# Splitting the prompt depthwise convolution between the Vector engine and the tensor engine

A Trainium2 kernel in raw Bass, reviewed for correctness before it was run.

## The reference

~~~python
import jax, jax.numpy as jnp
from jax import lax
import numpy as np
D_MODEL = 1024
BATCH = 1
SEQ = 1024
DEPTH = 1
DEC_BATCH = 8
DEC_SEQ = 1
PAST_LEN = 8192
PAGE_SIZE = 128
HEAD_DIM = 64
D_MIX = D_MODEL
N_Q_HEADS = 8
N_KV_HEADS = 2
Q_PER_KV = N_Q_HEADS // N_KV_HEADS
D_ATTN = N_Q_HEADS * HEAD_DIM
D_KV = N_KV_HEADS * HEAD_DIM
D_CONV = D_MIX - D_ATTN
WINDOW = 128
ATT_BLOCK = 128
CONV_WIDTH = 31
CONV_STATE = CONV_WIDTH - 1
D_IN = D_ATTN + 2 * D_KV + 2 * D_CONV
N_KEYS = 128
N_EXPERTS = N_KEYS * N_KEYS
PEER_HEADS = 8
PEER_TOPK = 16
D_KEY = 256
D_HALF = D_KEY // 2
PEER_CHUNK = 256
D_PLE = 256
EPS = 1e-6
NEG = -1e30
kernel_name = 'hymba_conformer_swa_peer_step'
def rmsnorm(x, g):
    xf = x.astype(jnp.float32)
    y = xf * lax.rsqrt(jnp.mean(xf * xf, axis=-1, keepdims=True) + EPS)
    return (y * g.astype(jnp.float32)).astype(x.dtype)
def layernorm(x, g, b):
    xf = x.astype(jnp.float32)
    mu = jnp.mean(xf, axis=-1, keepdims=True)
    xc = xf - mu
    y = xc * lax.rsqrt(jnp.mean(xc * xc, axis=-1, keepdims=True) + EPS)
    return (y * g.astype(jnp.float32) + b.astype(jnp.float32)).astype(x.dtype)
def alibi_slopes():
    s = np.array([2.0 ** (-8.0 * (h + 1) / N_Q_HEADS) for h in range(N_Q_HEADS)], np.float32)
    return jnp.asarray(s).reshape(N_KV_HEADS, Q_PER_KV, 1, 1)
def mixer_inputs(h, w_in, q_gain, k_gain):
    z = h @ w_in
    lead = h.shape[:-1]
    o1, o2, o3, o4 = D_ATTN, D_ATTN + D_KV, D_ATTN + 2 * D_KV, D_ATTN + 2 * D_KV + D_CONV
    q = rmsnorm(z[..., :o1].reshape(*lead, N_Q_HEADS, HEAD_DIM), q_gain)
    k = rmsnorm(z[..., o1:o2].reshape(*lead, N_KV_HEADS, HEAD_DIM), k_gain)
    v = z[..., o2:o3].reshape(*lead, N_KV_HEADS, HEAD_DIM)
    glu = z[..., o3:o4] * jax.nn.sigmoid(z[..., o4:])
    return q, k, v, glu
def sink_attention(q, k, v, sinks, dist, valid):
    s = jnp.einsum('...qhgd,...khd->...hgqk', q, k).astype(jnp.float32) * (HEAD_DIM ** -0.5)
    s = s - alibi_slopes() * dist.astype(jnp.float32)
    s = jnp.where(valid, s, NEG)
    sink = sinks.astype(jnp.float32).reshape(N_KV_HEADS, Q_PER_KV, 1, 1)
    m = jnp.maximum(jnp.max(s, axis=-1, keepdims=True), sink)
    e = jnp.exp(s - m)
    probs = e / (jnp.sum(e, axis=-1, keepdims=True) + jnp.exp(sink - m))
    return jnp.einsum('...hgqk,...khd->...qhgd', probs.astype(v.dtype), v)
def prompt_window_attention(q, k, v, sinks):
    B, S = q.shape[0], q.shape[1]
    nb = S // ATT_BLOCK
    qb = q.reshape(B, nb, ATT_BLOCK, N_KV_HEADS, Q_PER_KV, HEAD_DIM)
    kb = k.reshape(B, nb, ATT_BLOCK, N_KV_HEADS, HEAD_DIM)
    vb = v.reshape(B, nb, ATT_BLOCK, N_KV_HEADS, HEAD_DIM)
    prev = lambda t: jnp.concatenate([jnp.zeros_like(t[:, :1]), t[:, :-1]], axis=1)
    kk = jnp.concatenate([prev(kb), kb], axis=2)
    vv = jnp.concatenate([prev(vb), vb], axis=2)
    i = jnp.arange(ATT_BLOCK)[:, None]
    j = jnp.arange(2 * ATT_BLOCK)[None, :]
    dist = ATT_BLOCK + i - j
    band = (dist >= 0) & (dist <= WINDOW)
    has_prev = (jnp.arange(nb)[:, None, None] > 0) | (j >= ATT_BLOCK)[None]
    valid = (band[None] & has_prev)[:, None, None]
    out = sink_attention(qb, kk, vv, sinks, dist, valid)
    return out.reshape(B, S, D_ATTN)
def sample_window_attention(q, k, v, ck, cv, sinks):
    DB, T = q.shape[0], q.shape[1]
    kk = jnp.concatenate([ck, k], axis=1)
    vv = jnp.concatenate([cv, v], axis=1)
    qs = q.reshape(DB, T, N_KV_HEADS, Q_PER_KV, HEAD_DIM)
    i = jnp.arange(T)[:, None]
    j = jnp.arange(WINDOW + T)[None, :]
    dist = WINDOW + i - j
    valid = (dist >= 0) & (dist <= WINDOW)
    out = sink_attention(qs, kk, vv, sinks, dist, valid)
    return out.reshape(DB, T, D_ATTN), kk[:, -WINDOW:], vv[:, -WINDOW:]
def conv_branch(glu_hist, dw_w, dw_b, ln_g, ln_b):
    y = lax.conv_general_dilated(glu_hist, dw_w[:, None, :], window_strides=(1,), padding='VALID',
                                 dimension_numbers=('NWC', 'WIO', 'NWC'), feature_group_count=D_CONV)
    y = layernorm(y + dw_b, ln_g, ln_b)
    return jax.nn.silu(y)
def peer(h, w_pq, sub_keys, u_tab, v_tab):
    lead = h.shape[:-1]
    flat = h.reshape(-1, D_MODEL)
    n = flat.shape[0]
    pad = (-n) % PEER_CHUNK
    chunks = jnp.pad(flat, ((0, pad), (0, 0))).reshape(-1, PEER_CHUNK, D_MODEL)
    def one(xc):
        q = (xc @ w_pq).reshape(PEER_CHUNK, PEER_HEADS, 2, D_HALF)
        s = jnp.einsum('nhpd,pkd->nhpk', q, sub_keys).astype(jnp.float32)
        s1, i1 = lax.top_k(s[:, :, 0], PEER_TOPK)
        s2, i2 = lax.top_k(s[:, :, 1], PEER_TOPK)
        cand = (s1[..., :, None] + s2[..., None, :]).reshape(PEER_CHUNK, PEER_HEADS, PEER_TOPK * PEER_TOPK)
        cid = (i1[..., :, None] * N_KEYS + i2[..., None, :]).reshape(PEER_CHUNK, PEER_HEADS, PEER_TOPK * PEER_TOPK)
        top_s, pos = lax.top_k(cand, PEER_TOPK)
        eid = jnp.take_along_axis(cid, pos, axis=-1)
        g = jax.nn.softmax(top_s, axis=-1)
        act = jax.nn.gelu(jnp.einsum('nhkd,nd->nhk', u_tab[eid], xc).astype(jnp.float32), approximate=False)
        w = (g * act).astype(xc.dtype)
        return jnp.einsum('nhk,nhkd->nd', w, v_tab[eid])
    out = lax.map(one, chunks).reshape(-1, D_MODEL)[:n]
    return out.reshape(*lead, D_MODEL)
def finish(x, mixed, p, w_out, norm_ffn, peer_wq, peer_sub_keys, peer_u, peer_v, norm_ple, w_ple_proj, w_ple_gate):
    x = x + mixed @ w_out
    x = x + peer(rmsnorm(x, norm_ffn), peer_wq, peer_sub_keys, peer_u, peer_v)
    gate = jax.nn.sigmoid(rmsnorm(x, norm_ple) @ w_ple_gate)
    return x + (p @ w_ple_proj) * gate
def setup_inputs(seed: int = 0) -> dict:
    key = jax.random.key(seed)
    ks = jax.random.split(key, 26)
    nrm = lambda k, shape, s: s * jax.random.normal(k, shape, jnp.float32)
    L = DEPTH
    return {
        'x_prompt': nrm(ks[0], (BATCH, SEQ, D_MODEL), 1.0),
        'x_sample': nrm(ks[1], (DEC_BATCH, DEC_SEQ, D_MODEL), 1.0),
        'cache_k': nrm(ks[2], (L, DEC_BATCH, WINDOW, N_KV_HEADS, HEAD_DIM), 1.0),
        'cache_v': nrm(ks[3], (L, DEC_BATCH, WINDOW, N_KV_HEADS, HEAD_DIM), 1.0),
        'state_conv': nrm(ks[4], (L, DEC_BATCH, CONV_STATE, D_CONV), 0.5),
        'p_prompt': nrm(ks[5], (L, BATCH, SEQ, D_PLE), 1.0),
        'p_sample': nrm(ks[6], (L, DEC_BATCH, DEC_SEQ, D_PLE), 1.0),
        'norm_mix': 1.0 + nrm(ks[7], (L, D_MODEL), 0.01),
        'w_in': nrm(ks[8], (L, D_MODEL, D_IN), D_MODEL ** -0.5),
        'q_gain': 1.0 + nrm(ks[9], (L, HEAD_DIM), 0.01),
        'k_gain': 1.0 + nrm(ks[10], (L, HEAD_DIM), 0.01),
        'attn_sinks': nrm(ks[11], (L, N_Q_HEADS), 0.5),
        'conv_dw_w': nrm(ks[12], (L, CONV_WIDTH, D_CONV), CONV_WIDTH ** -0.5),
        'conv_dw_b': nrm(ks[13], (L, D_CONV), 0.01),
        'conv_ln_g': 1.0 + nrm(ks[14], (L, D_CONV), 0.01),
        'conv_ln_b': nrm(ks[15], (L, D_CONV), 0.01),
        'w_out': nrm(ks[16], (L, D_MIX, D_MODEL), D_MIX ** -0.5),
        'norm_ffn': 1.0 + nrm(ks[17], (L, D_MODEL), 0.01),
        'peer_wq': nrm(ks[18], (L, D_MODEL, PEER_HEADS * D_KEY), D_MODEL ** -0.5),
        'peer_sub_keys': nrm(ks[19], (L, 2, N_KEYS, D_HALF), D_HALF ** -0.5),
        'peer_u': nrm(ks[20], (L, N_EXPERTS, D_MODEL), D_MODEL ** -0.5),
        'peer_v': nrm(ks[21], (L, N_EXPERTS, D_MODEL), PEER_HEADS ** -0.5),
        'norm_ple': 1.0 + nrm(ks[22], (L, D_MODEL), 0.01),
        'w_ple_proj': nrm(ks[23], (L, D_PLE, D_MODEL), D_PLE ** -0.5),
        'w_ple_gate': nrm(ks[24], (L, D_MODEL, D_MODEL), D_MODEL ** -0.5),
    }
def reference(x_prompt, x_sample, cache_k, cache_v, state_conv, p_prompt, p_sample,
              norm_mix, w_in, q_gain, k_gain, attn_sinks, conv_dw_w, conv_dw_b, conv_ln_g, conv_ln_b,
              w_out, norm_ffn, peer_wq, peer_sub_keys, peer_u, peer_v, norm_ple, w_ple_proj, w_ple_gate):
    xp, xs = x_prompt, x_sample
    nk_p, nv_p, nc_p, nk_s, nv_s, nc_s = [], [], [], [], [], []
    for i in range(DEPTH):
        h = rmsnorm(xp, norm_mix[i])
        q, k, v, glu = mixer_inputs(h, w_in[i], q_gain[i], k_gain[i])
        att = prompt_window_attention(q, k, v, attn_sinks[i])
        conv_in = jnp.concatenate([jnp.zeros((glu.shape[0], CONV_STATE, D_CONV), glu.dtype), glu], axis=1)
        cvo = conv_branch(conv_in, conv_dw_w[i], conv_dw_b[i], conv_ln_g[i], conv_ln_b[i])
        mixed = jnp.concatenate([att, cvo], axis=-1)
        nk_p.append(k[:, -WINDOW:])
        nv_p.append(v[:, -WINDOW:])
        nc_p.append(conv_in[:, -CONV_STATE:])
        xp = finish(xp, mixed, p_prompt[i], w_out[i], norm_ffn[i], peer_wq[i], peer_sub_keys[i],
                    peer_u[i], peer_v[i], norm_ple[i], w_ple_proj[i], w_ple_gate[i])
        h = rmsnorm(xs, norm_mix[i])
        q, k, v, glu = mixer_inputs(h, w_in[i], q_gain[i], k_gain[i])
        att, kw, vw = sample_window_attention(q, k, v, cache_k[i], cache_v[i], attn_sinks[i])
        conv_in = jnp.concatenate([state_conv[i], glu], axis=1)
        cvo = conv_branch(conv_in, conv_dw_w[i], conv_dw_b[i], conv_ln_g[i], conv_ln_b[i])
        mixed = jnp.concatenate([att, cvo], axis=-1)
        nk_s.append(kw)
        nv_s.append(vw)
        nc_s.append(conv_in[:, -CONV_STATE:])
        xs = finish(xs, mixed, p_sample[i], w_out[i], norm_ffn[i], peer_wq[i], peer_sub_keys[i],
                    peer_u[i], peer_v[i], norm_ple[i], w_ple_proj[i], w_ple_gate[i])
    return (xp, xs, jnp.stack(nk_p), jnp.stack(nv_p), jnp.stack(nc_p), jnp.stack(nk_s), jnp.stack(nv_s), jnp.stack(nc_s))
_drawn_inputs = setup_inputs
def setup_inputs(seed=0):
    import zlib
    import numpy as np
    out = dict(_drawn_inputs(seed))
    spreads = {}
    factors = {'norm_mix': 4.67,
     'q_gain': 8.0,
     'k_gain': 5.15,
     'conv_dw_b': 3.571,
     'conv_ln_g': 21.601,
     'conv_ln_b': 18.775,
     'norm_ffn': 12.784,
     'norm_ple': 200.0,
     'attn_sinks': 33.562}
    for name, (base, spread) in spreads.items():
        noise = np.random.default_rng([zlib.crc32(name.encode()), seed]).standard_normal(out[name].shape)
        drawn = base * np.exp(spread * noise) if base else spread * noise
        out[name] = __import__('jax').numpy.asarray(drawn.astype(out[name].dtype))
    for name, factor in factors.items():
        out[name] = (out[name] * factor).astype(out[name].dtype)
    return out
~~~

## The kernel before

This version passed the check below.

Parts that the change does not touch are left out, as marked.

~~~python
import concourse.bass as bass
from concourse import mybir
from contextlib import ExitStack
F32 = mybir.dt.float32
U32 = mybir.dt.uint32
ALU = mybir.AluOpType
ACT = mybir.ActivationFunctionType
AX = mybir.AxisListType
P = 128
D = 1024
KD = D // P
SEQ = 1024
NT = SEQ // P
NB = 8
HEADS, KV, HD = 8, 2, 64
GROUP = HEADS // KV
QW, KW = HEADS * HD, KV * HD
CONV = D - QW
CT = CONV // P
TAPS = 31
HIST = TAPS - 1
DIN = QW + 2 * KW + 2 * CONV
ZK, ZV, ZA, ZG = QW, QW + KW, QW + 2 * KW, QW + 2 * KW + CONV
WIN = 2 * P
SKEYS = P + 1
EPS = 1e-6
NEG = -1e30
AHEAD = 42136
ARENA = 52900
BANK = 512
PH = 8
TOPK = 16
NKEY = 128
CHOICES = PH * TOPK
DPLE = 256
RING = 8
PAIRS = CHOICES // (2 * RING)
PE_PAIRS = 2
PE_SLOTS = 5
DVE_SLOTS = RING - PE_SLOTS
PARTS = 4
DIAGS = 2
PE_FIRST = PE_PAIRS * 2 * RING
MIXED_TURNS = 2 * (PAIRS - PE_PAIRS)
PE_STEPS = PE_FIRST + MIXED_TURNS * PE_SLOTS
DVE_STEPS = MIXED_TURNS * DVE_SLOTS
class Chain:
    def __init__(self, eng, sem, base=0):
        self.eng, self.sem, self.base, self.n = eng, sem, base, 0
    def link(self, ins):
        self.n += 1
        ins.then_inc(self.sem, 1)
        self.eng.wait_ge(self.sem, self.base + self.n)
def carve(arena, start):
    at = [start]
    def take(*shape):
# ... lines 57 to 65 left out
        return view
    take.at = at
    return take
def over_partitions(vector, n):
    return vector.partition_broadcast(n)
def hymba_step(nc, x_prompt, x_sample, cache_k, cache_v, state_conv, p_prompt, p_sample, norm_mix, w_in,
# ... lines 72 to 75 left out
    with ExitStack() as ctx:
        def sb(name, shape, dt=F32):
            return ctx.enter_context(nc.sbuf_tensor(name, shape, dt))
        ident = sb("ident", [P, P])
        eps = sb("eps", [P, 1])
        norm_cols = sb("norm_cols", [P, 2, KD])
        arena = sb("arena", [P, ARENA])
        ahead = carve(arena, 0)
        wq_main = ahead(KD - 1, 2 * PH * P)
        main_end = ahead.at[0]
        ahead.at[0] = AHEAD
        ranking = dict(
            wq_main=wq_main,
            wq_last=ahead(2 * PH * P),
            xq=ahead(D),
            gain=ahead(D),
            key_rows=ahead(2, P),
            keysT=ahead(2, NKEY),
            hT=ahead(KD, P),
            q_cand=ahead(2 * PH, P),
            scores=ahead(2 * PH, NKEY),
            current=ahead(CHOICES).bitcast(U32),
            small=ahead(8))
        for name in ("wq_in", "rank_rows_in", "xq_landed", "xq_rms", "hn_ready", "hnT_ready", "hT_copied", "keysT_ready",
                     "keysT_copied", "act_rank_step", "dve_rank_step"):
            ranking[name] = ctx.enter_context(nc.semaphore(name))
        x1 = nc.dram_tensor("x1", (NT + 1, P, D), F32, kind="Internal").ap()
        mixer(nc, ident, eps, norm_cols, arena, x1, x_prompt, x_sample, cache_k[0], cache_v[0], state_conv[0],
              norm_mix, w_in[0], q_gain, k_gain, attn_sinks, conv_dw_w[0], conv_dw_b, conv_ln_g, conv_ln_b,
              w_out[0], norm_ple, new_k_prompt, new_v_prompt, new_conv_prompt, new_k_sample, new_v_sample,
              new_conv_sample, ranking, norm_ffn, peer_wq[0], peer_sub_keys[0])
        experts(nc, ident, eps, norm_cols, arena, main_end, ahead.at[0], x1, p_prompt[0], p_sample[0],
                peer_u[0], peer_v[0], w_ple_proj[0], w_ple_gate[0], ranking, y_prompt, y_sample)
def mixer(nc, ident, eps, norm_cols, arena, x1, x_prompt, x_sample, cache_k, cache_v, state_conv, norm_mix, w_in,
          q_gain, k_gain, attn_sinks, conv_dw_w, conv_dw_b, conv_ln_g, conv_ln_b, w_out, norm_ple,
# ... lines 111 to 114 left out
    with ExitStack() as ctx:
        def sem(name):
            return ctx.enter_context(nc.semaphore(name))
        ZB = ctx.enter_context(nc.psum_tensor("ZB", [P, 4 * BANK], F32))
        TB = ctx.enter_context(nc.psum_tensor("TB", [P, 4 * BANK], F32))
        take = carve(arena, 0)
        win_w = take(KD, DIN)
        wout_w = take(KD, D)
# ... lines 123 to 160 left out
        st_rows = probs.rearrange("p a b -> p (a b)")[:, 0:2 * CONV].rearrange("p (g c) -> p g c", g=2)
        hist = hT.rearrange("p a b -> p (a b)")[:, 0:CT * NB * TAPS].rearrange("p (c b j) -> p c b j", c=CT, b=NB)
        prod = squares[:, 0:CT * NB * TAPS].rearrange("p (c b j) -> p c b j", c=CT, b=NB)
        assert take.at[0] <= ARENA, take.at[0]
        s_qT = TB[:, 0:QW].rearrange("p (i t) -> p i t", t=P)
        ssq, rms, rstd = stat[:, 0:1], stat[:, 1:2], stat[:, 2:3]
# ... lines 167 to 170 left out
        bn6, mv, rms_c, rstd_c, dsink = more[:, 16:22], more[:, 22:24], more[:, 24:25], more[:, 25:26], more[:, 26:34]
        assert take.at[0] <= AHEAD, take.at[0]
        const_made, const_in, out_w_in = sem("const_made"), sem("const_in"), sem("w_out_in")
        win_in = [sem(f"w_in_in{k}") for k in range(KD)]
        rows_in, cols_T, cols_made = sem("const_rows_in"), sem("const_cols_T"), sem("const_cols_made")
        window_cleared = sem("window_cleared")
        x_landed, res_landed, x1_stored = sem("x_landed"), sem("x_res_landed"), sem("x1_stored")
        squared, xn_ready, xT_ready, hT_ready, z_ready = (sem(n) for n in ("x_squared", "xn_ready", "xT_ready", "hT_ready", "z_ready"))
        qk_squared, qk_summed, qk_rms, sig_ready = sem("qk_squared"), sem("qk_summed"), sem("qk_rms_ready"), sem("gate_ready")
        v_ready = sem("v_ready")
        qk_ready, glu_ready, qkT_ready, gluT_ready = sem("qk_ready"), sem("glu_ready"), sem("qkT_ready"), sem("gluT_ready")
        qk_copied, s_ready, m_ready, bias_set, e_ready = sem("qk_copied"), sem("scores_ready"), sem("max_ready"), sem("bias_set"), sem("exp_ready")
        p_ready, pT_ready, pT_copied, att_ready, att_copied = sem("probs_ready"), sem("probsT_ready"), sem("probsT_copied"), sem("att_ready"), sem("att_copied")
        conv_done, c_ready, cvar_ready, crms_ready = sem("conv_done"), sem("conv_tok_ready"), sem("conv_var_ready"), sem("conv_rms_ready")
        ln_ready, lnT_ready, cy_ready, mix_ready, o_ready, x1_ready = (sem(n) for n in ("ln_ready", "lnT_ready", "conv_affine_ready", "mixed_ready", "w_out_ready", "x1_ready"))
        tail_stored, samples_in, outs_stored, copied_over = sem("prompt_tail_stored"), sem("samples_in"), sem("outs_stored"), sem("caches_copied")
        sbias_in, kT_ready, kT_copied, stT_ready, hist_ready = sem("sbias_in"), sem("cacheT_ready"), sem("cacheT_copied"), sem("stateT_ready"), sem("hist_ready")
        zero_stored = sem("x1_pad_stored")
        act_step, dve_step, act_on, dve_on, pool_on = sem("act_step"), sem("dve_step"), sem("act_on"), sem("dve_on"), sem("pool_on")
        kT_new, bias_out = sem("new_key_copied"), sem("bias_row_stored")
        bias_row = nc.dram_tensor("bias_row", (1, HEADS, SKEYS), F32, kind="Internal").ap()
        gluT_copied = sem("gluT_copied")
        zero_ready, new_glu_taken = sem("zeros_ready"), sem("new_glu_taken")
        s_probs = qT.rearrange("p i t -> p (i t)")[0:HEADS * NB, 0:SKEYS]
        s_probsT = qT.rearrange("p i t -> p (i t)")[:, 256:256 + HEADS * NB]
        pool_step = sem("pool_step")
        def hold(eng, carrier, s, value):
            eng.wait_ge(s, value)
            eng.sem_inc(carrier, 1)
        block = ctx.enter_context(nc.Block())
        @block.sync
        def _(sp):
            def load_x(t):
                sp.wait_ge(xn_ready, t)
                sp.dma_start(x_in, x_prompt[0, bass.ds(t * P, P), :]).then_inc(x_landed, 16)
            sp.dma_start(x_in, x_prompt[0, 0:P, :]).then_inc(x_landed, 16)
            sp.dma_start(chan_rows[0:TAPS, :], conv_dw_w).then_inc(rows_in, 16)
            sp.dma_start(chan_rows[TAPS:TAPS + 1, :], conv_dw_b).then_inc(rows_in, 16)
            sp.dma_start(chan_rows[TAPS + 1:TAPS + 2, :], conv_ln_g).then_inc(rows_in, 16)
            sp.dma_start(chan_rows[TAPS + 2:TAPS + 3, :], conv_ln_b).then_inc(rows_in, 16)
            sp.dma_start(norm_rows[0:KD, :], norm_mix[0].rearrange("(k p) -> k p", p=P)).then_inc(rows_in, 16)
            sp.dma_start(norm_rows[KD:2 * KD, :], norm_ple[0].rearrange("(k p) -> k p", p=P)).then_inc(rows_in, 16)
# ... lines 213 to 289 left out
        def _(pool):
# ... lines 291 to 296 left out
            nc.gpsimd.memset(vwin[:, 0, :], 0.0).then_inc(window_cleared, 1)
            nc.gpsimd.memset(gluT[:, :, 0:HIST], 0.0).then_inc(window_cleared, 1)
            steps.link(nc.gpsimd.iota(probs[:, 0, :], [[-1, WIN]], base=P, channel_multiplier=1,
                                      allow_small_or_imprecise_dtypes=True))
# ... lines 301 to 323 left out
        A_FIRST, A_STEPS = 2, 11
        @block.scalar
        def _(act):
            def x_norm(t, R, steps):
                hold(act, act_on, x_landed, (t + 1) * 16)
                steps.link(nc.scalar.activation(squares[0:R, :], x_in[0:R, :], ACT.Square, accum_out=ssq[0:R, :]))
                nc.scalar.activation(rms[0:R, :], ssq[0:R, :], ACT.Sqrt, bias=eps[0:R, :], scale=1.0 / D).then_inc(squared, 1)
            def evacuate(t, R):
                act.wait_ge(z_ready, t + 1)
                nc.scalar.activation(squares[0:R, 0:QW + KW], ZB[0:R, 0:QW + KW], ACT.Square).then_inc(qk_squared, 1)
                if R == NB:
                    act.wait_ge(tail_stored, 48)
                nc.scalar.activation(vwin[0:R, 1, :], ZB[0:R, ZV:ZV + KW], ACT.Copy).then_inc(v_ready, 1)
                act.wait_ge(qk_summed, t + 1)
                nc.scalar.activation(rms10[0:R, :], ss10[0:R, :], ACT.Sqrt, bias=eps[0:R, :], scale=1.0 / HD).then_inc(qk_rms, 1)
            def gate_sigmoid(t, R):
                nc.scalar.activation(gate[0:R, :], ZB[0:R, ZG:ZG + CONV], ACT.Sigmoid).then_inc(sig_ready, 1)
# ... lines 341 to 351 left out
            act.wait_ge(cols_T, 1)
            nc.scalar.activation(chan[:, :, :], TB[:, 0:CT * P].rearrange("p (c j) -> p c j", c=CT)[:, :, 0:TAPS + 3], ACT.Copy).then_inc(cols_made, 1)
            nc.scalar.activation(norm_cols[:, :, :], TB[:, BANK:BANK + 2 * KD].rearrange("p (a k) -> p a k", a=2), ACT.Copy).then_inc(cols_made, 1)
            def heads_copy(t):
                act.wait_ge(qkT_ready, t + 1)
                nc.scalar.activation(qT[:, :, :], TB[:, 0:QW].rearrange("p (i t) -> p i t", t=P), ACT.Copy)
                nc.scalar.activation(kwin[:, P:WIN], TB[:, QW:QW + P], ACT.Copy).then_inc(qk_copied, 1)
            def prompt_tile(t, next_rows, norm_rows):
                steps = Chain(act, act_step, t * A_STEPS + A_FIRST)
# ... lines 361 to 367 left out
                act.wait_ge(pT_ready, t + 1)
                nc.scalar.activation(probsT[:, :, :], TB[:, :].rearrange("p (a b) -> p a b", b=P), ACT.Copy).then_inc(pT_copied, 1)
                act.wait_ge(att_ready, t + 1)
                nc.scalar.activation(mixedT[:, 0:GROUP, :], TB[:, 0:QW].rearrange("p (i t) -> p i t", t=P), ACT.Copy).then_inc(att_copied, 1)
                steps.link(nc.scalar.activation(kwin[:, 0:P], kwin[:, P:WIN], ACT.Copy))
                steps.link(nc.scalar.activation(vwin[:, 0, :], vwin[:, 1, :], ACT.Copy))
                evacuate(t + 1, next_rows)
                conv_rms(t, P)
                gate_sigmoid(t + 1, next_rows)
                conv_affine(t, P)
                if norm_rows:
                    heads_copy(t + 1)
                assert steps.n == (A_STEPS if norm_rows else A_STEPS - 1), steps.n
            steps = Chain(act, act_step)
            act.wait_ge(const_made, 2)
            x_norm(0, P, steps)
            act.wait_ge(window_cleared, 3)
            evacuate(0, P)
            gate_sigmoid(0, P)
            heads_copy(0)
            x_norm(1, P, steps)
            assert steps.n == A_FIRST, steps.n
            with act.Fori(0, NT - 2) as t:
                prompt_tile(t, P, P)
            prompt_tile(NT - 2, P, NB)
            prompt_tile(NT - 1, NB, 0)
            t, R, rows = NT, NB, HEADS * NB
            steps = Chain(act, act_step, t * A_STEPS + A_FIRST - 1)
            act.wait_ge(gluT_ready, t + 1)
            nc.scalar.activation(hist[:, :, :, HIST], ZB[:, 0:CT * P].rearrange("p (c k) -> p c k", c=CT)[:, :, 0:NB],
                                 ACT.Copy).then_inc(new_glu_taken, 1)
            act.wait_ge(qkT_ready, t + 1)
            act.wait_ge(const_made, 4)
            for kv in range(KV):
                half = slice(kv * HD, (kv + 1) * HD)
                nc.scalar.activation(q_blocks[half, :].rearrange("p (b s) -> p b s", s=72)[:, :, kv * GROUP:(kv + 1) * GROUP],
                                     s_qT[half, :, 0:NB].rearrange("p i b -> p b i"), ACT.Copy)
            act.wait_ge(sbias_in, NB * 16)
            nc.scalar.activation(keysT[:, :, P], TB[:, QW:QW + NB], ACT.Copy).then_inc(kT_new, 1)
            act.wait_ge(kT_ready, 1)
            nc.scalar.activation(keysT[:, :, 0:P], ZB[:, 0:NB * P].rearrange("p (b k) -> p b k", k=P), ACT.Copy).then_inc(kT_copied, 1)
            act.wait_ge(stT_ready, 1)
            for g in range(2):
                last = nc.scalar.activation(hist[:, :, 4 * g:4 * g + 4, 0:HIST],
                                            TB[:, 2 * BANK + g * CT * P:2 * BANK + (g + 1) * CT * P].rearrange("p (c k) -> p c k", c=CT)
                                            [:, :, 0:4 * HIST].rearrange("p c (b j) -> p c b j", j=HIST), ACT.Copy)
            last.then_inc(hist_ready, 1)
            act.wait_ge(m_ready, t + 1)
            steps.link(nc.scalar.activation(s_probs, s_probs, ACT.Exp, bias=ntop[0:rows, 0:1], accum_out=den[0:rows, 0:1]))
            nc.scalar.activation(esink[0:rows, 0:1], dsink[0:rows, 0:1], ACT.Exp).then_inc(e_ready, 1)
            act.wait_ge(pT_ready, t + 1)
            nc.scalar.activation(s_probsT, TB[:, BANK:BANK + rows], ACT.Copy)
            nc.scalar.activation(new_T[0:NB, 0:rows], TB[0:NB, 2 * BANK:2 * BANK + rows], ACT.Copy).then_inc(pT_copied, 1)
            act.wait_ge(att_ready, t + 1)
            for kv in range(KV):
                half = slice(kv * HD, (kv + 1) * HD)
                last = nc.scalar.activation(mixedT[half, 0:GROUP, 0:NB],
                                            TB[half, 3 * BANK:3 * BANK + rows].rearrange("p (b h) -> p h b", h=HEADS)
                                            [:, kv * GROUP:(kv + 1) * GROUP, :], ACT.Copy)
            last.then_inc(att_copied, 1)
            conv_rms(t, R)
            conv_affine(t, R)
            act.wait_ge(ranking["xq_landed"], 16)
            Chain(act, ranking["act_rank_step"]).link(nc.scalar.activation(
                ranking["q_cand"].rearrange("p a b -> p (a b)")[:, 0:D], xq, ACT.Square, accum_out=small[:, 0:1]))
            nc.scalar.activation(small[:, 1:2], small[:, 0:1], ACT.Sqrt, bias=eps[:, :], scale=1.0 / D).then_inc(ranking["xq_rms"], 1)
            act.wait_ge(ranking["hnT_ready"], 1)
            nc.scalar.activation(ranking["hT"], TB[:, 0:D].rearrange("p (k t) -> p k t", t=P), ACT.Copy).then_inc(ranking["hT_copied"], 1)
            act.wait_ge(ranking["keysT_ready"], 1)
            nc.scalar.activation(ranking["keysT"], TB[:, 3 * BANK:3 * BANK + 2 * P].rearrange("p (s k) -> p s k", s=2),
                                 ACT.Copy).then_inc(ranking["keysT_copied"], 1)
        FIRST_TAPS, EARLY_TAPS = 7, 7
        D_FIRST, D_STEPS = 4 + FIRST_TAPS, 42
        TT = nc.vector.tensor_tensor
        @block.vector
        def _(dve):
            def x_norm(t, R, steps):
                dve.wait_ge(squared, t + 1)
                steps.link(nc.vector.reciprocal(rstd[0:R, :], rms[0:R, :]))
                nc.vector.tensor_scalar(xn[0:R, :], x_in[0:R, :], rstd[0:R, :], None, ALU.mult).then_inc(xn_ready, 1)
            def x_gain(t, R):
                dve.wait_ge(xT_ready, t + 1)
                TT(hT[:, :, 0:R], ZB[:, 0:D].rearrange("p (k t) -> p k t", k=KD)[:, :, 0:R],
                   norm_cols[:, 0, :].unsqueeze(2).to_broadcast([P, KD, R]), ALU.mult).then_inc(hT_ready, 1)
            def qk_sums(t, R):
                dve.wait_ge(qk_squared, t + 1)
                nc.vector.tensor_reduce(ss10[0:R, :], squares[0:R, 0:QW + KW].rearrange("p (h d) -> p h d", d=HD), AX.X,
                                        ALU.add).then_inc(qk_summed, 1)
# ... lines 456 to 488 left out
            def residual(t, R, bank=2):
                dve.wait_ge(o_ready, t + 1)
                dve.wait_ge(res_landed, (t + 1) * 16)
                TT(x_res[0:R, :], ZB[0:R, bank * BANK:(bank + 2) * BANK], x_res[0:R, :], ALU.add).then_inc(x1_ready, 1)
            def conv_tap(j):
                for c in range(CT):
                    src, w = gluT[:, c, j:j + P], chan[:, c, j:j + 1]
                    if j == 0:
                        last = nc.vector.tensor_scalar(acc[:, c, :], src, w, chan[:, c, TAPS:TAPS + 1], ALU.mult, ALU.add)
                    else:
                        last = nc.vector.scalar_tensor_tensor(out=acc[:, c, :], in0=src, scalar=w, in1=acc[:, c, :],
                                                              op0=ALU.mult, op1=ALU.add)
                return last
            def first_taps(t, steps):
                dve.wait_ge(gluT_copied, t + 1)
                for j in range(FIRST_TAPS):
                    steps.link(conv_tap(j))
            def prompt_tile(t, next_rows, norm_rows, first=False):
                steps = Chain(dve, dve_step, t * D_STEPS + D_FIRST)
                dve.wait_ge(s_ready, t + 1)
                dve.wait_ge(bias_set, t + 1)
                flat = probs.rearrange("p h k -> p (h k)")
                steps.link(nc.vector.scalar_tensor_tensor(out=flat, in0=TB[:, :], scalar=HD ** -0.5,
                                                          in1=bias.rearrange("p h k -> p (h k)"), op0=ALU.mult, op1=ALU.add))
                steps.link(nc.vector.tensor_reduce(top[:, :], probs[:, :, :], AX.X, ALU.max))
                steps.link(TT(top[:, :], top[:, :], sinks[:, :], ALU.max))
                steps.link(TT(dsink[:, :], sinks[:, :], top[:, :], ALU.subtract))
                nc.vector.tensor_scalar(ntop[:, :], top[:, :], -1.0, None, ALU.mult).then_inc(m_ready, 1)
                x_gain(t + 1, next_rows)
                if not first:
                    residual(t - 1, P)
                for j in range(FIRST_TAPS, FIRST_TAPS + EARLY_TAPS):
                    steps.link(conv_tap(j))
                dve.wait_ge(e_ready, t + 1)
                steps.link(TT(den[:, :], den[:, :], esink[:, :], ALU.add))
                steps.link(nc.vector.reciprocal(rden[:, :], den[:, :]))
                TT(probs[:, :, :], probs[:, :, :], rden[:, :].unsqueeze(2).to_broadcast([P, HEADS, WIN]), ALU.mult).then_inc(p_ready, 1)
                for j in range(FIRST_TAPS + EARLY_TAPS, TAPS - 1):
                    steps.link(conv_tap(j))
                conv_tap(TAPS - 1).then_inc(conv_done, 1)
                steps.link(nc.vector.tensor_copy(gluT[:, :, 0:HIST], gluT[:, :, P:P + HIST]))
                qk_sums(t + 1, next_rows)
                conv_norm(t, P, steps)
                heads_and_glu(t + 1, next_rows, steps)
                silu(t, P)
                if norm_rows:
                    gluT_copy(t + 1)
                    x_norm(t + 2, norm_rows, steps)
                    first_taps(t + 1, steps)
                assert steps.n == (D_STEPS if norm_rows else D_STEPS - 1 - FIRST_TAPS), steps.n
            steps = Chain(dve, dve_step)
            dve.wait_ge(cols_made, 2)
            x_norm(0, P, steps)
            x_gain(0, P)
            dve.wait_ge(const_in, (3 + NB) * 16)
# ... lines 544 to 549 left out
            dve.wait_ge(const_made, 3)
            assert steps.n == D_FIRST, steps.n
            prompt_tile(0, P, P, first=True)
            with dve.Fori(1, NT - 2) as t:
# ... lines 554 to 569 left out
            steps.link(nc.vector.tensor_reduce(acc[:, :, 0:NB], prod, AX.X, ALU.add))
            TT(acc[:, :, 0:NB], acc[:, :, 0:NB], chan[:, :, TAPS:TAPS + 1].to_broadcast([P, CT, NB]), ALU.add).then_inc(conv_done, 1)
            dve.wait_ge(e_ready, t + 1)
            steps.link(TT(den[0:rows, 0:1], den[0:rows, 0:1], esink[0:rows, 0:1], ALU.add))
# ... lines 574 to 586 left out
        def _(pe):
# ... lines 588 to 596 left out
            def product(R, c, k):
                cols = slice(c * BANK, min((c + 1) * BANK, DIN))
                return nc.tensor.matmul(ZB[0:R, cols], hT[:, k, 0:R], win_w[:, k, cols], start=(k == 0), stop=(k == KD - 1))
            def project(R, banks):
                for c in banks:
# ... lines 602 to 604 left out
            def heads_and_glu(t, R):
                pe.wait_ge(qk_ready, t + 1)
                for i in range(GROUP):
                    transpose(TB[:, i * P:i * P + R], qk[0:R, i * P:(i + 1) * P], R)
                transpose(TB[:, QW:QW + R], qk[0:R, QW:QW + KW], R).then_inc(qkT_ready, 1)
                pe.wait_ge(glu_ready, t + 1)
                for c in range(CT):
                    last = transpose(ZB[:, c * P:c * P + R], glu[0:R, c * P:(c + 1) * P], R)
                last.then_inc(gluT_ready, 1)
            def scores(t):
                pe.wait_ge(qk_copied, t + 1)
                for h in range(HEADS):
                    kv, i = divmod(h, GROUP)
                    half = slice(kv * HD, (kv + 1) * HD)
                    last = nc.tensor.matmul(TB[:, h * WIN:(h + 1) * WIN], qT[half, i, :], kwin[half, :], start=True, stop=True)
                last.then_inc(s_ready, 1)
            def conv_norm(t, R):
                pe.wait_ge(conv_done, t + 1)
                pe.wait_ge(pT_copied, t + 1)
                for c in range(CT):
                    last = transpose(TB[0:R, BANK + c * P:BANK + (c + 1) * P], acc[:, c, 0:R], P)
                last.then_inc(c_ready, 1)
                pe.wait_ge(ln_ready, t + 1)
                for c in range(CT):
                    last = transpose(TB[:, 2 * BANK + c * P:2 * BANK + c * P + R], xn[0:R, c * P:(c + 1) * P], R)
                last.then_inc(lnT_ready, 1)
            def mixed_out(t, R, part, banks=(0, 1), first_bank=2):
                for c in banks:
                    for k in range(part * GROUP, (part + 1) * GROUP):
                        last = nc.tensor.matmul(ZB[0:R, (first_bank + c) * BANK:(first_bank + c + 1) * BANK], mixedT[:, k, 0:R],
                                                wout_w[:, k, c * BANK:(c + 1) * BANK], start=(k == 0), stop=(k == KD - 1))
                return last
            pe.wait_ge(const_made, 1)
            pe.wait_ge(rows_in, 6 * 16)
            for c in range(CT):
                transpose(TB[:, c * P:c * P + TAPS + 3], chan_rows[0:TAPS + 3, c * P:(c + 1) * P], TAPS + 3)
            transpose(TB[:, BANK:BANK + 2 * KD], norm_rows[0:2 * KD, :], 2 * KD).then_inc(cols_T, 1)
            pe.wait_ge(cols_made, 2)
            def prompt_tile(t, next_rows, norm_rows, first=False):
                pe.wait_ge(hT_ready, t + 2)
                project(next_rows, (0, 1))
# ... lines 646 to 653 left out
                project(next_rows, (2,))
                pe.wait_ge(pT_copied, t + 1)
                for h in range(HEADS):
                    kv, i = divmod(h, GROUP)
# ... lines 658 to 672 left out
                scores(t + 1)
                mixed_out(t, P, 0, banks=(1,))
                x_transposes(t + 2, norm_rows, beside=t + 1)
                pe.wait_ge(mix_ready, t + 1)
                mixed_out(t, P, 1).then_inc(o_ready, 1)
            x_transposes(0, P)
            pe.wait_ge(hT_ready, 1)
            for k in range(KD):
                pe.wait_ge(win_in[k], 16)
                for c in range(4):
                    last = product(P, c, k)
            last.then_inc(z_ready, 1)
            heads_and_glu(0, P)
            scores(0)
            x_transposes(1, P, beside=0)
            prompt_tile(0, P, P, first=True)
            with pe.Fori(1, NT - 2) as t:
                prompt_tile(t, P, P)
            prompt_tile(NT - 2, P, NB)
            prompt_tile(NT - 1, NB, 0)
            t, rows = NT, HEADS * NB
            pe.wait_ge(samples_in, 4 * 16)
            pe.wait_ge(new_glu_taken, 1)
            for b in range(NB):
                last = transpose(ZB[:, b * P:(b + 1) * P], k_rows[:, b, :], P)
            last.then_inc(kT_ready, 1)
            pe.wait_ge(cy_ready, t)
            for g in range(2):
                for c in range(CT):
                    at = 2 * BANK + (g * CT + c) * P
                    last = transpose(TB[:, at:at + 4 * HIST], st_rows[0:4 * HIST, g, c * P:(c + 1) * P], 4 * HIST)
            last.then_inc(stT_ready, 1)
            mixed_out(t - 1, P, 0)
            pe.wait_ge(kT_copied, 1)
            pe.wait_ge(hist_ready, 1)
            for b in range(NB):
                last = nc.tensor.matmul(TB[0:rows, 0:SKEYS], q_blocks[:, b * rows:(b + 1) * rows], keysT[:, b, :],
                                        start=(b == 0), stop=(b == NB - 1))
            last.then_inc(s_ready, 1)
# ... lines 712 to 715 left out
            transpose(TB[:, 2 * BANK:2 * BANK + rows], new_rows[0:rows, :], rows).then_inc(pT_ready, 1)
            pe.wait_ge(pT_copied, t + 1)
            out = TB[:, 3 * BANK:3 * BANK + rows]
            nc.tensor.matmul(out, vwin[0:NB, 1, :], new_T[0:NB, 0:rows], start=True, stop=False)
# ... lines 720 to 736 left out
def experts(nc, ident, eps, norm_cols, arena, main_end, ahead_end, x1, p_prompt, p_sample, peer_u, peer_v,
# ... lines 738 to 743 left out
    with ExitStack() as ctx:
        def sem(name):
            return ctx.enter_context(nc.semaphore(name))
        QB = ctx.enter_context(nc.psum_tensor("QB", [P, 4 * BANK], F32))
        TP = ctx.enter_context(nc.psum_tensor("TP", [P, 2 * BANK], F32))
        VA = ctx.enter_context(nc.psum_tensor("VA", [P, 2 * BANK], F32))
# ... lines 750 to 794 left out
        choice_dram = nc.dram_tensor("sample_choices", (NB, CHOICES), U32, kind="Internal").ap()
        gates_dram = nc.dram_tensor("sample_gates", (NB, CHOICES), F32, kind="Internal").ap()
        h_dram = nc.dram_tensor("sample_h", (NB, D), F32, kind="Internal").ap()
# ... lines 798 to 824 left out
        def _(sp):
            def load_rank(q):
                sp.wait_ge(h_copied, q)
                sp.dma_start(xq, x1[bass.ds(q, 1), :, :].rearrange("o p d -> (o p) d")).then_inc(xq_landed, 16)
            def load_finish(f, first=False):
                if not first:
                    sp.wait_ge(y_stored, f * 16)
# ... lines 832 to 942 left out
        ACT_Q, ACT_F = 1, 1
        @block.scalar
        def _(act):
            def rank_norm(q):
                steps = Chain(act, act_q, q * ACT_Q)
                hold(act, act_on, xq_landed, (q + 1) * 16)
                steps.link(nc.scalar.activation(q_flat[:, 0:D], xq, ACT.Square, accum_out=ssq))
                nc.scalar.activation(rms, ssq, ACT.Sqrt, bias=eps[:, :], scale=1.0 / D).then_inc(xq_rms, 1)
                assert steps.n == ACT_Q
            def rank(q):
                act.wait_ge(hnT_ready, q + 1)
                nc.scalar.activation(hT, TP[:, :].rearrange("p (k t) -> p k t", t=P), ACT.Copy).then_inc(hT_copied, 1)
                act.wait_ge(q_ready, q)
                nc.scalar.activation(q_flat, QB[:, :], ACT.Copy).then_inc(q_copied, 1)
                act.wait_ge(sc_ready, q)
                nc.scalar.activation(scores.rearrange("p a b -> p (a b)"), QB[:, :], ACT.Copy).then_inc(sc_copied, 1)
            def finish(f, R, last_prompt=False):
                steps = Chain(act, act_f, f * ACT_F)
                act.wait_ge(pT_ready, f + 1)
                nc.scalar.activation(pT[:, :, 0:R], QB[:, 0:2 * P].rearrange("p (k t) -> p k t", t=P)[:, :, 0:R],
                                     ACT.Copy).then_inc(pT_copied, 1)
                act.wait_ge(x2_ready, f + 1)
                steps.link(nc.scalar.activation(ple[0:R, :], xf[0:R, :], ACT.Square, accum_out=ssq2[0:R, :]))
                nc.scalar.activation(rms2[0:R, :], ssq2[0:R, :], ACT.Sqrt, bias=eps[0:R, :], scale=1.0 / D).then_inc(x2_rms, 1)
                if last_prompt:
                    act.wait_ge(u_used, NT * CHOICES + NB)
                    nc.scalar.activation(gelu8, dots8, ACT.Gelu).then_inc(gelu_ready, 1)
                act.wait_ge(fin_ready, f + 1)
                nc.scalar.activation(h3[0:R, :], QB[0:R, D:2 * D], ACT.Sigmoid)
                nc.scalar.activation(ple[0:R, :], QB[0:R, 0:D], ACT.Copy).then_inc(fin_copied, 1)
                assert steps.n == ACT_F
            def exponentials(q):
                act.wait_ge(gate_shifted, q + 1)
                nc.scalar.activation(gates, gates, ACT.Exp).then_inc(gexp_ready, 1)
            def diagonal(t, count, slot, choice, first):
                if not first:
                    hold(act, act_on, vp_used, t * PE_STEPS + count - DIAGS + 1)
                nc.scalar.activation(diag[:, slot, :], ident[:, :], ACT.Copy,
                                     scale=weights[:, bass.ds(choice, 1)]).then_inc(diag_ready, 1)
            def tile(t, first):
                rank_norm(t + 1)
# ... lines 984 to 1000 left out
            for part in range(PARTS):
                bank = slice(part * BANK, (part + 1) * BANK)
                act.wait_ge(part_q_ready, part + 1)
                nc.scalar.activation(q_flat[:, bank], QB[:, bank], ACT.Copy).then_inc(part_q_copied, 1)
                act.wait_ge(part_sc_ready, part + 1)
                nc.scalar.activation(sc_flat[:, bank], QB[:, bank], ACT.Copy).then_inc(sc_copied if part == PARTS - 1 else part_sc_copied, 1)
            exponentials(0)
            tile(0, True)
# ... lines 1009 to 1012 left out
        DVE_Q, DVE_F, DVE_K, DVE_W = 1, 2, 21, 3
        TT = nc.vector.tensor_tensor
        @block.vector
        def _(dve):
# ... lines 1017 to 1068 left out
            def choose_part(part):
                if part < PARTS - 1:
                    dve.wait_ge(part_sc_copied, part + 1)
                else:
                    dve.wait_ge(sc_copied, 1)
                choose(0, part * PH // PARTS, (part + 1) * PH // PARTS, Chain(dve, dve_k, part * DVE_K)).then_inc(
                    chosen_ready if part == PARTS - 1 else part_chosen, 1)
            def shift_gates():
# ... lines 1077 to 1122 left out
            def tile(t, first):
# ... lines 1124 to 1152 left out
                hold(dve, dve_on, sc_copied, t + 2)
                choose(t + 1, 0, PH, Chain(dve, dve_k, (t + PARTS) * DVE_K)).then_inc(chosen_ready, 1)
                shift_gates()
                dve.wait_ge(xf_landed, (t + 1) * 16)
# ... lines 1157 to 1186 left out
        def _(pe):
# ... lines 1188 to 1199 left out
            def rank(q):
# ... lines 1201 to 1204 left out
                pe.wait_ge(hT_copied, q + 1)
                queries(range(2 * PH)).then_inc(q_ready, 1)
                pe.wait_ge(q_copied, q)
                key_scores(range(2 * PH)).then_inc(sc_ready, 1)
            def finish(f, R):
                pe.wait_ge(p_landed, (f + 1) * 16)
# ... lines 1211 to 1216 left out
                last.then_inc(pT_ready, 1)
                pe.wait_ge(pT_copied, f + 1)
                for c in range(0, D, BANK):
                    for k in range(2):
# ... lines 1221 to 1231 left out
                last.then_inc(fin_ready, 1)
            def add_row(t, count, slot, diagonal, turn, start=False, stop=False):
                pe.wait_ge(diag_ready, t * PE_STEPS + count + 1)
                pe.wait_ge(landed[slot], ((2 * t + 1) * CHOICES // RING + turn + 1) * 16)
                for c in range(0, D, BANK):
                    last = nc.tensor.matmul(VA[:, c:c + BANK], diag[:, diagonal, :], rows[:, slot, c:c + BANK], start=start, stop=stop)
                last.then_inc(vp_used, 1)
            def add_pair(t, pair, start=False):
                for s in range(2 * RING):
                    add_row(t, pair * 2 * RING + s, s % RING, s % DIAGS, 2 * pair + s // RING, start=start and s == 0)
            def add_mixed_pair(t, pair, stop=False):
                for half in range(2):
                    for i in range(PE_SLOTS):
# ... lines 1245 to 1285 left out
_INS = ['x_prompt', 'x_sample', 'cache_k', 'cache_v', 'state_conv', 'p_prompt', 'p_sample', 'norm_mix', 'w_in', 'q_gain',
        'k_gain', 'attn_sinks', 'conv_dw_w', 'conv_dw_b', 'conv_ln_g', 'conv_ln_b', 'w_out', 'norm_ffn', 'peer_wq',
        'peer_sub_keys', 'peer_u', 'peer_v', 'norm_ple', 'w_ple_proj', 'w_ple_gate']
_OUTS = [(1, SEQ, D), (NB, 1, D), (1, 1, P, KV, HD), (1, 1, P, KV, HD), (1, 1, HIST, CONV), (1, NB, P, KV, HD),
         (1, NB, P, KV, HD), (1, NB, HIST, CONV)]
def kernel(**inputs):
# ... lines 1292 to 1297 left out
    for name in _INS:
        a = _np.ascontiguousarray(inputs[name])
        arrays[f"in_{name}_dram"] = a
        args.append(nc.dram_tensor(f"in_{name}_dram", a.shape, _mybir.dt.from_np(a.dtype), kind="ExternalInput").ap())
    for i, shape in enumerate(_OUTS):
        args.append(nc.dram_tensor(f"out_{i}_dram", shape, _mybir.dt.float32, kind="ExternalOutput").ap())
# ... lines 1304 to 1307 left out
~~~

## The change

The Vector engine's chain of 31 convolution taps per prompt tile is long, so the last six taps move to the tensor engine. Each becomes a matmul of the shifted `gluT` window against a diagonal matrix of that tap's channel weights. The matmuls accumulate token-major in the PSUM bank that already receives the transposed convolution. The Vector engine's 25-tap partial sum then joins the same group through an identity matmul, which replaces the transpose. The diagonals are built once on the Scalar engine, in arena space that the expert ranking uses only later.

~~~diff
--- before.py
+++ after.py
@@ -18,8 +18,10 @@
 CONV = D - QW
 CT = CONV // P
 TAPS = 31
 HIST = TAPS - 1
+PE_TAPS = 6
+DVE_TAPS = TAPS - PE_TAPS
 DIN = QW + 2 * KW + 2 * CONV
 ZK, ZV, ZA, ZG = QW, QW + KW, QW + 2 * KW, QW + 2 * KW + CONV
 WIN = 2 * P
 SKEYS = P + 1
@@ -91,8 +93,9 @@
             gain=ahead(D),
             key_rows=ahead(2, P),
             keysT=ahead(2, NKEY),
             hT=ahead(KD, P),
+            tap_space=arena[:, ahead.at[0]:ahead.at[0] + 2 * PH * (P + NKEY)],
             q_cand=ahead(2 * PH, P),
             scores=ahead(2 * PH, NKEY),
             current=ahead(CHOICES).bitcast(U32),
             small=ahead(8))
@@ -185,8 +188,10 @@
         ln_ready, lnT_ready, cy_ready, mix_ready, o_ready, x1_ready = (sem(n) for n in ("ln_ready", "lnT_ready", "conv_affine_ready", "mixed_ready", "w_out_ready", "x1_ready"))
         tail_stored, samples_in, outs_stored, copied_over = sem("prompt_tail_stored"), sem("samples_in"), sem("outs_stored"), sem("caches_copied")
         sbias_in, kT_ready, kT_copied, stT_ready, hist_ready = sem("sbias_in"), sem("cacheT_ready"), sem("cacheT_copied"), sem("stateT_ready"), sem("hist_ready")
         zero_stored = sem("x1_pad_stored")
+        tap_diags = ranking["tap_space"][:, 0:PE_TAPS * CT * P].rearrange("p (j c k) -> p j c k", c=CT, k=P)
+        diags_made, pe_taps_done = sem("tap_diags_made"), sem("pe_taps_done")
         act_step, dve_step, act_on, dve_on, pool_on = sem("act_step"), sem("dve_step"), sem("act_on"), sem("dve_on"), sem("pool_on")
         kT_new, bias_out = sem("new_key_copied"), sem("bias_row_stored")
         bias_row = nc.dram_tensor("bias_row", (1, HEADS, SKEYS), F32, kind="Internal").ap()
         gluT_copied = sem("gluT_copied")
@@ -380,8 +385,14 @@
                 assert steps.n == (A_STEPS if norm_rows else A_STEPS - 1), steps.n
             steps = Chain(act, act_step)
             act.wait_ge(const_made, 2)
             x_norm(0, P, steps)
+            act.wait_ge(cols_made, 2)
+            for j in range(PE_TAPS):
+                for c in range(CT):
+                    last = nc.scalar.activation(tap_diags[:, j, c, :], ident[:, :], ACT.Copy,
+                                                scale=chan[:, c, DVE_TAPS + j:DVE_TAPS + j + 1])
+            last.then_inc(diags_made, 1)
             act.wait_ge(window_cleared, 3)
             evacuate(0, P)
             gate_sigmoid(0, P)
             heads_copy(0)
@@ -436,9 +447,9 @@
             act.wait_ge(ranking["keysT_ready"], 1)
             nc.scalar.activation(ranking["keysT"], TB[:, 3 * BANK:3 * BANK + 2 * P].rearrange("p (s k) -> p s k", s=2),
                                  ACT.Copy).then_inc(ranking["keysT_copied"], 1)
         FIRST_TAPS, EARLY_TAPS = 7, 7
-        D_FIRST, D_STEPS = 4 + FIRST_TAPS, 42
+        D_FIRST, D_STEPS = 4 + FIRST_TAPS, 42 - PE_TAPS
         TT = nc.vector.tensor_tensor
         @block.vector
         def _(dve):
             def x_norm(t, R, steps):
@@ -522,11 +533,13 @@
                 dve.wait_ge(e_ready, t + 1)
                 steps.link(TT(den[:, :], den[:, :], esink[:, :], ALU.add))
                 steps.link(nc.vector.reciprocal(rden[:, :], den[:, :]))
                 TT(probs[:, :, :], probs[:, :, :], rden[:, :].unsqueeze(2).to_broadcast([P, HEADS, WIN]), ALU.mult).then_inc(p_ready, 1)
-                for j in range(FIRST_TAPS + EARLY_TAPS, TAPS - 1):
+                for j in range(FIRST_TAPS + EARLY_TAPS, DVE_TAPS - 1):
                     steps.link(conv_tap(j))
-                conv_tap(TAPS - 1).then_inc(conv_done, 1)
+                conv_tap(DVE_TAPS - 1).then_inc(conv_done, 1)
+                dve.wait_ge(conv_done, t + 1)
+                dve.wait_ge(pe_taps_done, t + 1)
                 steps.link(nc.vector.tensor_copy(gluT[:, :, 0:HIST], gluT[:, :, P:P + HIST]))
                 qk_sums(t + 1, next_rows)
                 conv_norm(t, P, steps)
                 heads_and_glu(t + 1, next_rows, steps)
@@ -618,12 +631,23 @@
                     half = slice(kv * HD, (kv + 1) * HD)
                     last = nc.tensor.matmul(TB[:, h * WIN:(h + 1) * WIN], qT[half, i, :], kwin[half, :], start=True, stop=True)
                 last.then_inc(s_ready, 1)
             def conv_norm(t, R):
+                pe.wait_ge(pT_copied, t + 1)
+                if R == P:
+                    for c in range(CT):
+                        for j in range(PE_TAPS):
+                            at = DVE_TAPS + j
+                            last = nc.tensor.matmul(TB[:, BANK + c * P:BANK + (c + 1) * P], gluT[:, c, at:at + P],
+                                                    tap_diags[:, j, c, :], start=(c == 0 and j == 0), stop=False)
+                    last.then_inc(pe_taps_done, 1)
                 pe.wait_ge(conv_done, t + 1)
-                pe.wait_ge(pT_copied, t + 1)
                 for c in range(CT):
-                    last = transpose(TB[0:R, BANK + c * P:BANK + (c + 1) * P], acc[:, c, 0:R], P)
+                    out = TB[0:R, BANK + c * P:BANK + (c + 1) * P]
+                    if R == P:
+                        last = nc.tensor.matmul(out, acc[:, c, :], ident[:, :], start=False, stop=(c == CT - 1))
+                    else:
+                        last = transpose(out, acc[:, c, 0:R], P)
                 last.then_inc(c_ready, 1)
                 pe.wait_ge(ln_ready, t + 1)
                 for c in range(CT):
                     last = transpose(TB[:, 2 * BANK + c * P:2 * BANK + c * P + R], xn[0:R, c * P:(c + 1) * P], R)
@@ -684,8 +708,9 @@
             last.then_inc(z_ready, 1)
             heads_and_glu(0, P)
             scores(0)
             x_transposes(1, P, beside=0)
+            pe.wait_ge(diags_made, 1)
             prompt_tile(0, P, P, first=True)
             with pe.Fori(1, NT - 2) as t:
                 prompt_tile(t, P, P)
             prompt_tile(NT - 2, P, NB)
~~~

## The check

The check is the build for the chip, then a run in the instruction-level simulator with its race detector on. The run must end, and the outputs must be finite and agree with the reference within bounds. The ways it can end:

A. it passes
B. a data race: two accesses to the same memory (SBUF, PSUM or DRAM) that nothing orders, a PSUM bank conflict among them
C. a semaphore race: a wait that different increments can meet, or an increment or clear that is not ordered with a wait and can change what the wait sees
D. deadlock or hang: instructions wait on each other for ever, whether the build finds the cycle, the simulator stops, or the run times out
E. NaN or inf turns up in an output or on the way
F. wrong values: finite, but they differ from the reference by more than the check allows
G. a read of memory that was never written or still holds another tile's data, or an access out of bounds
H. the build refuses the kernel: no space, an operand or instruction that the hardware rules do not allow, or a check of the builder such as low-precision accumulation
I. the chip stops the program with an error

## The review, before the run

**PSUM group in TB bank 1 (highest risk).** The outputs `TB[:, BANK + c * P:...]` for c = 0..3 fill exactly one 512-column bank.
- Only `start=(c == 0 and j == 0)` clears. By the Trainium skill's PSUM page, that clears the written bits of the whole 2 KiB bank in every quadrant written, here all four.
- The first matmul on columns of c = 1, 2, 3 therefore overwrites the stale probabilities, and later ones add. A start per channel block would have erased the bits of earlier blocks before the identity matmuls.
- The only stop is on the last identity matmul of the bank, and nothing reads before `c_ready`.
- This depends on the simulator clearing by bank rather than by output columns.

**Bank 1 reuse.** The old code waited for `conv_done` before its first write; the new code writes after `pT_copied` alone.
- Score reads by the Vector engine precede `p_ready`. Probability reads by the Scalar engine end at `pT_copied`. The attention copy reads `TB[:, 0:QW]`, bank 0.
- The next bank 1 write, in `heads_and_glu(t + 1)`, still sits behind the Vector engine's `conv_norm(t)`. No collision found.

**gluT.**
- Before the PE read: `first_taps(t)` waits for `gluT_copied`, the history copy is linked, and both precede `p_ready` on the Vector engine. The probability transposes behind `pT_copied` need `p_ready`, so the order carries over.
- After the PE read: the history shift waits for `pe_taps_done`, t + 1, and `gluT_copy(t + 1)` follows it.
- Tap 24 reads columns 24..151, which overlap the shift's destination 0..29. The added wait on `conv_done` closes that same-engine hazard.

**Deadlock.** The new Vector wait stands directly after `conv_done`. The PE taps need `pT_copied(t + 1)`, which comes from `p_ready`, issued earlier in the same Vector trip. Between the new wait and the Vector `conv_norm` lie only the shift and `qk_sums`. Those feed the Scalar root and the Vector normalisation, and nothing visible on PE waits on them before its taps. No cycle found.

**Counts.**
- Linked taps after the early ones fall from 16 (14..29) to 10 (14..23), so `42 - PE_TAPS` = 36 is right and the assertion holds.
- `pe_taps_done` rises once on each of eight prompt tiles and is waited at 1..8. The sample tile (R = 8) neither raises nor waits for it.
- `diags_made` rises once, on the last of 24 in-order activations, and is waited once before tile 0.

**Diagonal storage.** `tap_space` is taken after `hT` and before `q_cand`, because keyword arguments are evaluated in order.
- It starts at 42136 + 5632 = 47768 and is 4096 wide, ending at 51864, below 52900. The diagonals use 6·4·128 = 3072.
- Mixer buffers end below `AHEAD`. The visible later writer is the Scalar square into `q_cand`. It runs after the Scalar engine has waited for the sample's `att_ready`, which follows all tap matmuls on PE.
- A hidden use of `q_cand` or `scores` as scratch, such as the zero pad, cannot be excluded.

**Inputs to the diagonals.** `chan` is guarded by `cols_made` >= 2 and `ident` by `const_made` >= 2; PE already trusts `ident` at 1. Copy with a per-partition scale is already used by `diagonal` in `experts`.

**Arithmetic.**
- `gluT[:, c, at:at + P]` as stationary against the diagonal gives glu[token + at, channel]·w, the same indexing as `conv_tap(at)`.
- `at` reaches 30, so the window ends at 158 = HIST + P.
- The identity matmul gives acc transposed. Bias enters once, at tap 0. The sample still reduces all 31 taps on the Vector engine.
- The change is only fp32 rounding and summation order.

**acc reuse.** `first_taps(t + 1)` follows the wait in `conv_norm(t)` for `c_ready`, which is raised after the last identity matmul.

**Least trusted place:** the single `start` covering four column blocks. After that come the elided uses of the borrowed arena range.

A 0.85, B 0.05, C 0.01, D 0.02, E 0.01, F 0.04, G 0.01, H 0.01, I 0.00

Forecast: A.

## The result

The version passed the check.

## An earlier try

An earlier version of this change failed with a data race:

~~~text
RaceCondition: Single-core race (core 0)
WRITE(arena) without proper synchronization with prior op READ(arena) which is DVE instruction #119, but this WRITE is only synchronized with DVE instructions through #118.
Prior Instruction I-706 : DVE TensorScalarPtr wait:S[dve_step]>=34 out=[dt.float32@arena_set+39160:[[52900, 128], [1, 128]]] in=[dt.float32@arena_set+30360:[[52900, 128], [1, 128]], dt.float32@arena_set+41232:[[52900, 128], [1, 1]], dt.float32@arena_set+39160:[[52900, 128], [1, 128]]] op0=AluOpType.mult reverse0=False op1=AluOpType.add reverse1=False apply_transpose=False is_tensor_scalar_addr=False is_scalar_tensor_tensor=True is_tensor_tensor_scan=False negate_second_output=False 
Current Instruction I-711 : DVE TensorCopy wait:S[pe_taps_done]>=1 out=[dt.float32@arena_set+30336:[[52900, 128], [158, 4], [1, 30]]] in=[dt.float32@arena_set+30464:[[52900, 128], [158, 4], [1, 30]]]  update:S[dve_step]++1
~~~

From that version to this one:

~~~diff
--- before.py
+++ after.py
@@ -531,18 +531,19 @@
                 for j in range(FIRST_TAPS, FIRST_TAPS + EARLY_TAPS):
                     steps.link(conv_tap(j))
                 dve.wait_ge(e_ready, t + 1)
                 steps.link(TT(den[:, :], den[:, :], esink[:, :], ALU.add))
                 steps.link(nc.vector.reciprocal(rden[:, :], den[:, :]))
                 TT(probs[:, :, :], probs[:, :, :], rden[:, :].unsqueeze(2).to_broadcast([P, HEADS, WIN]), ALU.mult).then_inc(p_ready, 1)
                 for j in range(FIRST_TAPS + EARLY_TAPS, DVE_TAPS - 1):
                     steps.link(conv_tap(j))
                 conv_tap(DVE_TAPS - 1).then_inc(conv_done, 1)
+                dve.wait_ge(conv_done, t + 1)
                 dve.wait_ge(pe_taps_done, t + 1)
                 steps.link(nc.vector.tensor_copy(gluT[:, :, 0:HIST], gluT[:, :, P:P + HIST]))
                 qk_sums(t + 1, next_rows)
                 conv_norm(t, P, steps)
                 heads_and_glu(t + 1, next_rows, steps)
                 silu(t, P)
                 if norm_rows:
                     gluT_copy(t + 1)
                     x_norm(t + 2, norm_rows, steps)
~~~

## Which parts matter

Each of these was run through the same check:

- the change without its part at lines 526 to 528 (from `for j in range(FIRST_TAPS + EARLY_TAPS, TAPS - 1):`) of the kernel before: was refused by the build ("AssertionError: 42 /   line 106, in hymba_step: mixer(nc, ident, eps, norm_cols, arena, x1, x_prompt, x_sample, cache_k[0], cache_v[0], state_conv[0], /   line 453, in mixer: @block.vector")
- the change without its part at lines 622 to 688 (from `pe.wait_ge(conv_done, t + 1)`) of the kernel before: deadlocked ("DeadlockException: Deadlock detected! / simulate(): machine quiescent with 26 timeline(s) still parked — deadlock: /   core 0 I-1583: parked on DeviceAcquire { device: Engine { engine: PE, component: WAIT_STAGE }, role: OTHER, parts: DeviceParts { mask: 65535, mode: 0 } }")

## Why

The riskiest place is the shift `steps.link(nc.vector.tensor_copy(gluT[:, :, 0:HIST], gluT[:, :, P:P + HIST]))`. It overwrites `gluT` columns 0..29 of every channel block.

**Against the Vector engine's last tap.** `conv_tap(DVE_TAPS - 1)` is tap 24. It reads columns 24..151, so it shares columns 24..29 with the shift's output.
- The loop's taps are linked on `dve_step`; this one only raises `conv_done`.
- In the kernel before, the last tap was 30 and read 30..157, clear of 0..29, so the shift did not have to wait for it. Moving the end of the chain made the same layout unsafe.
- The earlier try lacked only `dve.wait_ge(conv_done, t + 1)` and failed exactly there. The shift writes from 30336. I-706 reads from 30360, which is 24 columns on: tap 24, block 0.
- I-706's wait for `dve_step` 34 places it in tile 0: 11 before the tile, 4 score steps, 7 early taps, 2 denominator steps and 10 taps.
- Adding that one line turned the race into a pass.

**Against the tensor engine's taps.** Taps 25..29 also read columns that the shift writes. `dve.wait_ge(pe_taps_done, t + 1)` orders them, and `gluT_copy(t + 1)` comes later on the Vector engine. Dropping this wait alone was not run.

**Who raises `pe_taps_done`.** In code order, the Vector wait stands after `conv_tap(DVE_TAPS - 1)` and before the shift. The only increment is `last.then_inc(pe_taps_done, 1)` in the tensor engine's `conv_norm`, ahead of its `conv_done` wait.
- Without the tensor engine's part the machine went quiescent with 26 timelines parked.
- By the code, the Vector engine then waits on a semaphore that nobody raises. The tool line names only a parked PE instruction, not the semaphore.
- With the part, the only wait in `conv_norm` ahead of the taps is `pT_copied`. That follows `p_ready`, which the Vector engine raised earlier in the same trip, so the two waits form no cycle.

**Counts.** Ten linked taps (14..23) replace sixteen (14..29), and `42 - PE_TAPS` gives 36. Leaving out the part with the shortened tap loop was refused with `AssertionError: 42`: the kernel's own assertion found 42 links against 36.

**PSUM bank 1.** Four 128-column blocks fill one 512-column bank.
- `start=(c == 0 and j == 0)` opens the group once. Per the Trainium skill's PSUM page, that clears the written bits of the whole bank in the quadrants written. First writes to blocks 1..3 therefore overwrite old data, and the identity matmuls then add.
- A start per block would by that rule erase the bits of earlier blocks, so their identity matmuls would overwrite the six tap sums. That was not run.
- The pass fits the bank-wide rule, but no run isolates it.

**Layout and values.** With `gluT[:, c, at:at + P]` stationary and a diagonal moving, the product is `glu[token + at, channel]` times that tap's weight, token-major. `acc` against `ident` is its transpose. The bias enters once, in tap 0 on the Vector engine.

**Borrowed space.** The diagonals occupy columns 47768..50839, over `q_cand` and part of `scores`. The first later writer printed is the Scalar square into `q_cand`, behind the sample's `att_ready`. The race detector accepted every other access, including those in lines left out.

Not settled: whether the single `diags_made` wait is needed, and whether the change saves time.

## On a chip

No chip run is shown. The group with one `start` per bank rests on the bank × quadrant clearing that the Trainium skill's PSUM page reports as measured on trn2. Whether fp32 tap products round on the chip as in the simulator, and whether the split is faster, nothing shown settles.

## The review in hindsight

The forecast was right. The deciding step was "Tap 24 reads columns 24..151, which overlap the shift's destination 0..29. The added wait on `conv_done` closes that same-engine hazard." The earlier try raced on exactly that pair. The count of ten linked taps and 36 steps matches the first run with a part left out. The second fits the Vector engine's wait on `pe_taps_done` depending on the tensor engine's part, but does not test that it rises once on each prompt tile.

It put the single PSUM `start` first and named it least trusted. That is fair for this version, in which the hazard that had failed in the earlier try was already closed; that hazard got two sentences in the third section. The review did not say why the kernel before needed no such wait: tap 30 starts at column 30, just past the shift's output. That comparison shows that the change itself created the hazard.

The doubt about hidden uses of the `q_cand` and `scores` range was fairly marked as open; the pass answers it for the simulator.

## What to carry to other kernels

When a loop is shortened or its end moves to another engine, recompute which bytes the new last iteration touches. The old last one may have been left unordered because it happened to miss the next write, and the same engine's program order did not satisfy the race detector here. Check that a new wait inside a loop, with a threshold that grows, gets its increment on every trip, and change hard-coded step totals together with the links they count. Where the accumulations of several column blocks of one PSUM bank are open at once, check that no later start flag clears the bits of a block already begun, that the first matmul's start covers every quadrant the later ones write, and that the blocks share no columns.
